# A change to a kernel

A Trainium2 kernel in raw Bass. Each change is traced through the code before it is run; then its result is given, and at the end why.

## The inputs

From the reference program:

~~~python
D_MODEL = 1024
BATCH = 1
SEQ = 1024
DEPTH = 1
DEC_BATCH = 8
DEC_SEQ = 8
PAST_LEN = 256
PAGE_SIZE = 128
N_MEM = 256
A_HEADS = 4
A_QK_DIM = 64
A_V_DIM = 128
A_WIDTH = A_HEADS * A_V_DIM
G_HEADS = 4
G_K_DIM = 64
G_V_DIM = 128
G_WIDTH = G_HEADS * G_V_DIM
G_GATE_RANK = 16
G_GATE_TAU = 16.0
M_HEADS = 4
M_DIM = 128
M_WIDTH = M_HEADS * M_DIM
BRANCH_WIDTH = 512
N_BRANCH = 3
Q_BLOCK = 128
GLA_CHUNK = 64
EPS = 1e-6
IN_SIZES = (A_HEADS * 2 * A_QK_DIM, A_HEADS * 2 * A_QK_DIM, A_WIDTH, A_WIDTH,
            G_HEADS * G_K_DIM, G_HEADS * G_K_DIM, G_WIDTH, G_WIDTH, G_GATE_RANK,
            M_WIDTH, M_WIDTH, N_BRANCH * D_MODEL)
IN_COLS = sum(IN_SIZES)
kernel_name = "hybrid_diffattn_gla_memory_decode_step"
_drawn_inputs = setup_inputs
def setup_inputs(seed: int = 0) -> dict:
    key = jax.random.key(seed)
    ks = jax.random.split(key, 32)
    f32 = jnp.float32
    n_pages = PAST_LEN // PAGE_SIZE
    used = DEC_BATCH * n_pages
    n_pool = used + max(1, used // 4)
    nrm = lambda k, shape, s: jax.random.normal(k, shape, f32) * s
    gain = lambda k, shape: 1.0 + 0.02 * jax.random.normal(k, shape, f32)
    page_table = jax.random.permutation(ks[0], n_pool)[:used].reshape(DEC_BATCH, n_pages).astype(jnp.int32)
    return {
        "x_prompt": nrm(ks[1], (BATCH, SEQ, D_MODEL), 1.0),
        "x_sample": nrm(ks[2], (DEC_BATCH, DEC_SEQ, D_MODEL), 1.0),
        "cache_k_a": nrm(ks[3], (DEPTH, n_pool, PAGE_SIZE, A_HEADS, 2 * A_QK_DIM), 1.0),
        "cache_v_a": nrm(ks[4], (DEPTH, n_pool, PAGE_SIZE, A_HEADS, A_V_DIM), 1.0),
        "page_table": page_table,
        "state_gla": nrm(ks[5], (DEPTH, DEC_BATCH, G_HEADS, G_K_DIM, G_V_DIM), 0.3),
        "cache_mem_k": nrm(ks[6], (DEPTH, DEC_BATCH, N_MEM, M_HEADS, M_DIM), 1.0),
        "cache_mem_v": nrm(ks[7], (DEPTH, DEC_BATCH, N_MEM, M_HEADS, M_DIM), 1.0),
        "mem_prompt": nrm(ks[8], (BATCH, N_MEM, D_MODEL), 1.0),
        "norm_x": gain(ks[9], (DEPTH, D_MODEL)),
        "w_in": nrm(ks[10], (DEPTH, D_MODEL, IN_COLS), D_MODEL ** -0.5),
        "g_qa": gain(ks[11], (DEPTH, A_QK_DIM)),
        "g_ka": gain(ks[12], (DEPTH, A_QK_DIM)),
        "lam": nrm(ks[13], (DEPTH, 4, A_QK_DIM), 0.1),
        "g_oa": gain(ks[14], (DEPTH, A_V_DIM)),
        "w_a2": nrm(ks[15], (DEPTH, G_GATE_RANK, G_HEADS * G_K_DIM), G_GATE_RANK ** -0.5),
        "b_a": nrm(ks[16], (DEPTH, G_HEADS * G_K_DIM), 0.1),
        "g_ob": gain(ks[17], (DEPTH, G_V_DIM)),
        "g_qm": gain(ks[18], (DEPTH, M_DIM)),
        "g_km": gain(ks[19], (DEPTH, M_DIM)),
        "norm_mem": gain(ks[20], (DEPTH, D_MODEL)),
        "w_mkv": nrm(ks[21], (DEPTH, D_MODEL, 2 * M_WIDTH), D_MODEL ** -0.5),
        "w_branch": nrm(ks[22], (DEPTH, N_BRANCH, BRANCH_WIDTH, D_MODEL), BRANCH_WIDTH ** -0.5),
        "w_o": nrm(ks[23], (DEPTH, D_MODEL, D_MODEL), D_MODEL ** -0.5),
    }
def setup_inputs(seed=0):
    import zlib
    import numpy as np
    out = dict(_drawn_inputs(seed))
    spreads = {}
    factors = {'g_qa': 8.0,
     'g_ka': 3.108,
     'lam': 8.0,
     'g_oa': 8.0,
     'g_ob': 8.0,
     'g_qm': 8.0,
     'g_km': 2.905,
     'norm_mem': 2.928}
    for name, (base, spread) in spreads.items():
        noise = np.random.default_rng([zlib.crc32(name.encode()), seed]).standard_normal(out[name].shape)
        drawn = base * np.exp(spread * noise) if base else spread * noise
        out[name] = __import__('jax').numpy.asarray(drawn.astype(out[name].dtype))
    for name, factor in factors.items():
        out[name] = (out[name] * factor).astype(out[name].dtype)
    return out
~~~

## The kernel

This version passes the check below. Parts that the changes do not touch are left out, as marked.

~~~python
import math
from contextlib import ExitStack
import numpy as np
import concourse.bass as bass
from concourse import mybir
F32 = mybir.dt.float32
F32R = mybir.dt.float32r
I32 = mybir.dt.int32
ALU = mybir.AluOpType
ACT = mybir.ActivationFunctionType
AX = mybir.AxisListType
P = 128
D = 1024
KD = D // P
NP_TOK, NS_TOK = 1024, 64
T = NP_TOK + NS_TOK
NMEM = 256
H = 4
W = 512
KW = W // P
NB = 8
QB = 8
# ... lines 23 to 29 left out
C_AQ, C_AK, C_AV, C_AZ = 0, 512, 1024, 1536
C_GQ, C_GK, C_GV, C_GZ, C_GR = 2048, 2304, 2560, 3072, 3584
C_MQ, C_MZ, C_GL = 3600, 4112, 4624
PT = NP_TOK // P
CH = [(0, 364), (364, 364), (728, 360)]
# ... lines 35 to 73 left out
    jobs, stage = [], {}
# ... lines 75 to 92 left out
JOBS, STAGE = heavy_jobs()
# ... lines 94 to 98 left out
    first, last = {}, {}
# ... lines 100 to 107 left out
        last[key] = n
    return [(key, last[key]) for key in first]
LOADS = ring_loads()
LOAD_OF = {key: i for i, (key, _) in enumerate(LOADS)}
# ... lines 112 to 141 left out
ROWS_TILE = lambda r: P if r < PT else NS_TOK
def parts_before(seq, n):
    return sum(1 for x in seq if x < n)
def hybrid_step(nc, x_prompt, x_sample, cache_k, cache_v, page_table, state_gla, mem_k, mem_v,
# ... lines 146 to 150 left out
    def sb(name, shape, dt=F32):
        return ctx.enter_context(nc.sbuf_tensor(name, shape, dt))
    def sem(name):
        return ctx.enter_context(nc.semaphore(name))
    xs = x_sample.rearrange("b q d -> (b q) d")
    NMT = NMEM // P
    TILES = [(mem_prompt[0, t * P:(t + 1) * P, :], P) for t in range(NMT)] + \
            [(x_prompt[0, t * P:(t + 1) * P, :], P) for t in range(PT)] + [(xs, NS_TOK)]
# ... lines 159 to 165 stand in the diff
            names = "abcd"[:len(shape)]
            return v.rearrange(f"p ({' '.join(names)}) -> p {' '.join(names)}",
                               **{c: s for c, s in zip(names, shape)})
        def at(off, shape):
            return shaped(arena[:, off:off + int(np.prod(shape))], shape)
        def part(name, off, shape):
            n = int(np.prod(shape))
            t = nc.alloc_sbuf_tensor_at(name, [P, n], F32R, offset=arena_base + 4 * off)
            return shaped(t[:, 0:n], shape)
        def pairs_of(name, places, width):
            return [part(f"{name}{i}_{x}", o + 2 * width * x, [2, width])
                    for i, (o, n) in enumerate(places) for x in range(n)]
        hT = at(0, [KD, T])
# ... lines 179 to 188 left out
        ring = [at(35072 + 2048 * i, [2048]) for i in range(2)]
        mkT, mv = at(39168, [H, NMEM]), at(39168 + 1024, [2, W])
        SCR = 41216
# ... lines 192 to 195 left out
        S = [at(SCR + 2048 * i, [2, NP_TOK]) for i in range(2)]
# ... lines 197 to 202 left out
        WIN = NS_TOK - QB + NS_TOK * H
# ... lines 204 to 209 left out
        lsig = at(GT, [2, T])
        gr = at(GT + 2176, [T])
        keep = at(GT + 3264, [T])
# ... lines 213 to 217 left out
        kdt = at(GT + 2816, [256])
        kdz = [at(GT + 3072 + 256 * i, [2, P]) for i in range(2)]
        att = at(GT + 3584, [H, P])
# ... lines 221 to 250 stand in the diff
        og = at(TAIL + 728 + 1024, [W])
        small = {k: sb("t_" + k, [P, tab[k].shape[1]]) for k in SMALL}
        ident, meanm = small["ident"], small["mean"]
        half_t, batch_t, comb_t = small["half"], small["batch"], small["comb"]
        gmask = small["gmask"][:, :].rearrange("p (l t) -> p l t", l=4)
        gx, gmem = sb("gx", [P, KD]), sb("gmem", [P, KD])
        gka_row, gkm_row = sb("gka_row", [P, 64]), sb("gkm_row", [P, P])
        ba_col = sb("ba_col", [P, 2])
        gcol = sb("gcol", [P, 4])
        GQA, GQM, GOA, GOB = range(4)
        eps = sb("eps", [P, 1])
# ... lines 262 to 273 left out
        hv_full = [sem("hv_full0"), sem("hv_full1")]
        hv_free = [sem("hv_free0"), sem("hv_free1")]
        ring_in = [sem("ring_in0"), sem("ring_in1")]
        tm_w = [sem(f"tm_w{i}") for i in range(7)]
        wo_in = sem("wo_in")
        first_in, consts_in = sem("first_in"), sem("consts_in")
        eps_ready, consts_ready = sem("eps_ready"), sem("consts_ready")
        x_loaded = [sem("x_loaded0"), sem("x_loaded1")]
        root_done, xn_done, xt_full, xt_done = (sem(k) for k in ("root_done", "xn_done", "xt_full", "xt_done"))
        sq_done, gsum_done, groot_done, nrm_done = (sem(k) for k in ("sq_done", "gsum_done", "groot_done", "nrm_done"))
        tr_full, tr_free = sem("tr_full"), sem("tr_free")
        rows_out = [sem("rows_out0"), sem("rows_out1")]
        out_done = sem("out_done")
        tanh_done = sem("tanh_done")
        dve_step, act_step = sem("dve_step"), sem("act_step")
        alibi_in, alibi_ready = sem("alibi_in"), sem("alibi_ready")
        sc_full, sc_read, nmx_ready, p_ready, a_ready = (sem(k) for k in ("sc_full", "sc_read", "nmx_ready", "p_ready", "a_ready"))
        pv_done = sem("pv_done")
        qpad_zero, qpad_ready, new_keys = sem("qpad_zero"), sem("qpad_ready"), sem("new_keys")
        tabs_in, pt_in = sem("tabs_in"), sem("pt_in")
        k_in, v_in = [sem("k_in0"), sem("k_in1")], [sem("v_in0"), sem("v_in1")]
        ktr_full, kts_copied = [sem("ktr_full0"), sem("ktr_full1")], [sem("kts_copied0"), sem("kts_copied1")]
        ss_full, ss_read = sem("ss_full"), sem("ss_read")
        gw_in, lg_full, lg_read, lsig_done, bb_ready = (sem(k) for k in ("gw_in", "lg_full", "lg_read", "lsig_done", "bb_ready"))
        gd_in, gd_exp, kd_ready, kdz_ready, u_full, st_ready = (sem(k) for k in ("gd_in", "gd_exp", "kd_ready", "kdz_ready", "u_full", "st_ready"))
        lv_in, lv_exp, lv_ready, at_full, masked, att_ready = (sem(k) for k in ("lv_in", "lv_exp", "lv_ready", "at_full", "masked", "att_ready"))
        st_in, st_out = [sem(f"st_in{i}") for i in range(3)], [sem(f"st_out{i}") for i in range(3)]
        vb_done, st_zero, bst_ready, bu_full = sem("vb_done"), sem("st_zero"), sem("bst_ready"), sem("bu_full")
        madd_done = sem("madd_done")
        m_full, m_max, m_exp, m_ready, om_full, mt_done = (sem(k) for k in ("m_full", "m_max", "m_exp", "m_ready", "om_full", "mt_done"))
        ats_zero, atsm_zero, otok_ready, os_full = sem("ats_zero"), sem("atsm_zero"), sem("otok_ready"), sem("os_full")
        qm_zero, qm_ready, ms_full = sem("qm_zero"), sem("qm_ready"), sem("ms_full")
# ... lines 306 to 311 stand in the diff
        o_full, o_free, osq_done, oroot_done, tail_done = (sem(k) for k in ("o_full", "o_free", "osq_done", "oroot_done", "tail_done"))
        def hv_wait_full(eng, n):
            eng.wait_ge(hv_full[n % 2], n // 2 + 1)
        def hv_wait_free(eng, n):
            eng.wait_ge(hv_free[n % 2], n // 2 + 1)
        def bc(ap, k):
            return ap.unsqueeze(2).to_broadcast([ap.shape[0], ap.shape[1], k])
        def norm_wait(eng, n):
            if JOBS[n][1] in ("k", "mk"):
                eng.wait_ge(nrm_done, KJ.index(n) + 1)
            else:
                hv_wait_free(eng, n)
        def nrm_of(n):
            return (nrmM if JOBS[n][1] == "mq" else nrm)[NJ.index(n) % 2]
        def tanh_reader(n):
            return n if JOBS[n][0] == "cols" else n + 1
        def slot_count(i):
# ... lines 329 to 335 stand in the diff
            x = NS_TOK - QB + NS_TOK * h - QB * b
            return buf[:, j, x:x + NS_TOK]
        def z_of(kind):
            return {"az": azT, "gz": gzT, "mz": mzT}[kind]
        def norm_dest(n):
            kind, r = JOBS[n][1], JOBS[n][2]
            dst = {"mk": mkT, "q": qT, "k": kT, "mq": mqT}[kind]
            rows = P if kind == "mk" else ROWS_TILE(r)
# ... lines 344 to 359 left out
        def _(pool):
            for n in STAGE["X"]:
                _, kind, r = JOBS[n]
# ... lines 363 to 368 left out
                elif kind in ("v", "mv"):
                    hv_wait_free(pool, n)
# ... lines 371 to 389 left out
            for x in range(2):
                pool.tensor_copy(kTsA[x][:, :, PAST:NSK], kT[:, :, NP_TOK:T]).then_inc(new_keys, 1)
# ... lines 392 to 395 left out
            pool.dma_start(gla_prompt[0, 0].rearrange("(k e) d v -> (e d) k v", e=2), St[(2 * PT) % 3])\
                .then_inc(st_out[(2 * PT) % 3], 16)
            for b in range(NB):
# ... lines 399 to 405 stand in the diff
            for h in range(H):
                if h:
                    pool.wait_ge(qm_ready, h)
                pool.tensor_copy(qpadM[:, h, :, 8 * h:8 * h + 8],
                                 mqT[:, h, NP_TOK:T].rearrange("p (b q) -> p b q", b=NB)).then_inc(qm_ready, 1)
            pool.wait_ge(qm_ready, H)
            for s in ("PB", "PM"):
                for n in STAGE[s]:
                    kind, br, f, c = JOBS[n]
                    if kind == "up":
                        x = 3 * KD * (br - 1) + 3 * f + c
                        c0, cw = CH[c]
                        hv_wait_free(pool, n)
                        if x:
                            pool.wait_ge(madd_done, x)
                        pool.tensor_tensor(out=merged[:, f, c0:c0 + cw], in0=merged[:, f, c0:c0 + cw],
                                           in1=tmp[x % 2][:, 0:cw], op=ALU.add).then_inc(madd_done, 1)
            for r in range(PT + 1):
                rows = ROWS_TILE(r)
                for j in range(2):
                    hv_wait_free(pool, STAGE["O"][2 * r + j])
                dst = y_prompt[0, r * P:(r + 1) * P, :] if r < PT else y_sample.rearrange("b q d -> (b q) d")
                pool.dma_start(dst, y_row[r % 2][0:rows, :]).then_inc(y_out[r % 2], 16)
        @block.sync
        def _(sp):
# ... lines 431 to 435 left out
            def load_slot(i):
                key, _ = LOADS[i]
                if i >= 2:
                    hv_wait_full(sp, LOADS[i - 2][1])
                slot, done = ring[i % 2], ring_in[i % 2]
                if key[0] == "pair":
                    _, br, f = key
                    c0 = C_GL + br * D + f * P
                    sp.dma_start(slot[:, 0:1024].rearrange("p (k n) -> p k n", k=KD),
                                 w_in[0, :, c0:c0 + P].rearrange("(k p) n -> p k n", p=P)).then_inc(done, 16)
                    sp.dma_start(slot[:, 1024:1536].rearrange("p (k n) -> p k n", k=KW),
                                 w_branch[0, br, :, f * P:(f + 1) * P].rearrange("(k p) n -> p k n", p=P))\
                        .then_inc(done, 16)
                else:
                    kind, f2 = key
                    c0 = {"az": C_AZ, "gq": C_GQ, "gk": C_GK, "gz": C_GZ, "gr": C_GR, "mz": C_MZ}[kind] + 256 * f2
                    wd = 16 if kind == "gr" else 256
                    sp.dma_start(slot[:, 0:KD * wd].rearrange("p (k n) -> p k n", k=KD),
                                 w_in[0, :, c0:c0 + wd].rearrange("(k p) n -> p k n", p=P)).then_inc(done, 16)
# ... lines 455 to 484 left out
            hv_wait_free(sp, STAGE["X"][-1])
# ... lines 486 to 492 left out
            sp.dma_start(new_t, tab["new"].rearrange("p (b t) -> p b t", b=NB)).then_inc(tabs_in, 16)
# ... lines 494 to 512 left out
            sp.wait_ge(pv_done, NU + NB)
            sp.dma_start(w_gv, w_in[0, :, C_GV:C_GV + W].rearrange("(k p) n -> p k n", p=P)).then_inc(tm_w[4], 16)
# ... lines 515 to 519 left out
            for b in range(NB):
# ... lines 521 to 523 left out
                else:
                    sp.wait_ge(st_out[x], 16 * (b // 3 + (x == 1)))
                sp.dma_start(St[x], state_gla[0, b].rearrange("(k e) d v -> (e d) k v", e=2))\
                    .then_inc(st_in[x], 16)
            MZ0 = LOAD_OF[("mz", 0)]
            load_slot(MZ0)
            load_slot(MZ0 + 1)
            for x in range(3):
                sp.wait_ge(st_out[x], 48)
# ... lines 533 to 557 stand in the diff
                if r >= 2:
                    hv_wait_free(sp, STAGE["O"][2 * (r - 2) + 1])
                src = x_prompt[0, r * P:(r + 1) * P, :] if r < PT else xs
                sp.dma_start(x_res[r % 2][0:ROWS_TILE(r), :], src).then_inc(xr_in[r % 2], 16)
            sp.wait_ge(y_out[0], 16 * ((PT + 2) // 2))
            sp.wait_ge(y_out[1], 16 * ((PT + 1) // 2))
            for x in range(3):
                sp.wait_ge(st_out[x], 48)
# ... lines 566 to 569 left out
        def _(pe):
# ... lines 571 to 573 left out
            def hv_begin(n):
                if n >= 2:
                    hv_wait_free(pe, n - 2)
# ... lines 577 to 582 left out
            def heavy(n):
# ... lines 584 to 586 left out
                if job[0] == "rows":
                    _, kind, r = job
                    i = {"mk": 0, "mv": 6, "q": 1, "k": 2, "v": 3, "gv": 4, "mq": 5}[kind]
                    pe.wait_ge(tm_w[i], 16)
                    rows = P if kind in ("mk", "mv") else ROWS_TILE(r)
                    if kind in ("mk", "mv"):
                        src, w = hT_mem, w_mem[:, :, W * (kind == "mv"):W * (kind == "mv") + W]
                    else:
                        src, w = hT, {1: wX[0], 2: wX[1], 3: wX[2], 4: w_gv, 5: w_mq}[i]
# ... lines 596 to 598 left out
                    for k in range(KD):
                        last = nc.tensor.matmul(bank[0:rows, :], src[:, k, r * P:r * P + rows],
                                                w[:, k, :], start=(k == 0), stop=(k == KD - 1))
# ... lines 602 to 608 stand in the diff
                        pe.wait_ge(mt_split, r - 1)
                        o = slice(j * W, (j + 1) * W)
                        last = split_product(bank[0:rows, :], [(m_hi[r % 2][:, k, 0:rows], m_lo[r % 2][:, k, 0:rows],
                                                                wo_hi[k // 2][:, k % 2, o], wo_lo[k // 2][:, k % 2, o]) for k in range(KD)])
# ... lines 613 to 619 stand in the diff
                    if job[0] == "cols":
                        i = LOAD_OF[(kind, f // 2)]
                        m = 16 if kind == "gr" else P
                        w = ring[i % 2][:, 0:KD * (16 if kind == "gr" else 256)].rearrange("p (k n) -> p k n", k=KD)
                        w = w[:, :, (f % 2) * P:(f % 2) * P + m]
                        src, kb, loads = hT, KD, 1 + i // 2
                    else:
                        i = LOAD_OF[("pair", kind, f)]
                        m = P
                        if job[0] == "gate":
                            w, src, kb = ring[i % 2][:, 0:1024].rearrange("p (k n) -> p k n", k=KD), hT, KD
                        else:
                            w = ring[i % 2][:, 1024:1536].rearrange("p (k n) -> p k n", k=KW)
# ... lines 633 to 644 stand in the diff
                        return
                    if job[0] == "up" and f == 0 and c == 0:
                        pe.wait_ge(*((tail_done, PT + 1), (tail_done, 2 * (PT + 1)), (mt_done, PT + 1))[kind])
                    for k in range(kb):
                        last = nc.tensor.matmul(bank[0:m, 0:cw], w[:, k, :], src[:, k, c0:c0 + cw],
# ... lines 650 to 662 left out
            def norm_transposes(n):
                _, rows = norm_dest(n)
# ... lines 665 to 679 left out
            def scores(u):
                i, h = u // H, u % H
                nk = (i + 1) * P
# ... lines 683 to 756 left out
            def tail_mean(k):
                n, _ = tail_of(k)
# ... lines 759 to 763 left out
            hv_wait_free(pe, STAGE["X"][-1])
# ... lines 765 to 805 left out
            for c, (c0, cw) in enumerate(CH):
                hv_wait_free(pe, STAGE["R"][c])
# ... lines 808 to 838 left out
            hv_wait_free(pe, STAGE["V"][-1])
# ... lines 840 to 902 left out
            def m_scores(i):
# ... lines 904 to 909 left out
                last.then_inc(m_full, 1)
# ... lines 911 to 936 left out
            def m_sample_scores(b):
                if b == 0:
                    pe.wait_ge(qm_ready, H)
# ... lines 940 to 959 left out
            pe.wait_ge(tr_free, TRN["norm", STAGE["Q"][-1]] + 1)
# ... lines 961 to 992 left out
        def _(act):
# ... lines 994 to 1000 left out
            def heavy(n):
                job = JOBS[n]
                bank = HV[n % 2]
                if job[0] == "rows":
                    _, kind, r = job
                    rows = P if kind in ("mk", "mv") else ROWS_TILE(r)
                    hv_wait_full(act, n)
                    if kind in NORMED:
                        m, g = NJ.index(n), W // NORMED[kind]
                        if m:
                            act.wait_ge(gsum_done, m)
                        nc.scalar.activation(sq[0:rows, :], bank[0:rows, :], ACT.Square).then_inc(sq_done, 1)
                        act.wait_ge(gsum_done, m + 1)
                        nc.scalar.activation(gstat[0:rows, 1, 0:g], gstat[0:rows, 0, 0:g], ACT.Sqrt,
                                             bias=eps[0:rows, :], scale=float(g) / W).then_inc(groot_done, 1)
                    else:
                        dst = {"v": vA, "mv": mv, "gv": gv}[kind][0:rows, r, :]
                        nc.scalar.copy(dst, bank[0:rows, :]).then_inc(hv_free[n % 2], 1)
                elif job[0] == "out":
                    return
                else:
                    _, kind, f, c = job
                    c0, cw = CH[c]
                    if job[0] == "up":
                        return
                    hv_wait_full(act, n)
                    if n in ZJ:
                        m = ZJ.index(n)
                        if m >= 2:
                            hv_wait_free(act, tanh_reader(ZJ[m - 2]))
                        out = nc.scalar.activation(tanh[m % 2][:, 0:cw], bank[:, 0:cw], ACT.Tanh, scale=0.5)
                        out.then_inc(hv_free[n % 2] if job[0] == "gate" else tanh_done, 1)
                    elif kind == "gr":
                        nc.scalar.copy(gr[0:16, c0:c0 + cw], bank[0:16, 0:cw]).then_inc(hv_free[n % 2], 1)
                    else:
                        dst, s = (gqT, 0.125) if kind == "gq" else (gkT, 1.0)
                        nc.scalar.mul(dst[:, f, c0:c0 + cw], bank[:, 0:cw], s).then_inc(hv_free[n % 2], 1)
            def row_stat(t):
# ... lines 1039 to 1044 left out
                nc.scalar.activation(rstat[0:n, 1:2], rstat[0:n, 0:1], ACT.Sqrt, bias=eps[0:n, :],
                                     scale=1.0 / D).then_inc(root_done, 1)
            def norm_evict(n):
# ... lines 1048 to 1051 left out
                if g is None:
                    nc.scalar.copy(dst, src).then_inc(tr_free, 1)
# ... lines 1054 to 1066 left out
            def tail_square(k):
                n, _ = tail_of(k)
# ... lines 1069 to 1072 left out
            def tail_root(k):
                n, _ = tail_of(k)
# ... lines 1075 to 1078 left out
            def exps(u):
                nk = (u // H + 1) * P
# ... lines 1081 to 1085 left out
            def weights_evict(u, g):
# ... lines 1087 to 1090 left out
                nc.scalar.copy(aT[u % 2][:, b0 * P:b1 * P], TR[:, 0:(b1 - b0) * P]).then_inc(tr_free, 1)
# ... lines 1092 to 1143 left out
            act.wait_ge(pv_done, NU + NB)
# ... lines 1145 to 1166 left out
            def decayed_evict(r):
# ... lines 1168 to 1171 left out
                nc.scalar.copy(kdt[0:n, :], TR[0:n, 0:256]).then_inc(tr_free, 1)
# ... lines 1173 to 1197 left out
            decayed_evict(PT)
            for n in jobs[1:]:
                heavy(n)
# ... lines 1201 to 1212 stand in the diff
                if i:
                    act.wait_ge(tr_full, TRN["m", i - 1, 1] + 1)
                b0 = 2 * (i % 2)
                for h in range(H):
                    last = nc.scalar.activation(Pm[:, h, :], sc_all[:, b0 + h // 2, NMEM * (h % 2):NMEM * (h % 2 + 1)],
                                                ACT.Exp, bias=nmx[:, h:h + 1], accum_out=psum_r[:, h:h + 1])
                last.then_inc(m_exp, 1)
            def m_evict(i, g):
                tr_wait("m", i, g)
                if i:
                    act.wait_ge(om_full, i)
                nc.scalar.copy(PmT[:, 4 * g:4 * g + 4, :], TR[:, :].rearrange("p (x t) -> p x t", x=4)).then_inc(tr_free, 1)
# ... lines 1225 to 1237 stand in the diff
                if b:
# ... lines 1239 to 1251 stand in the diff
                else:
                    act.wait_ge(atsm_zero, 1)
                for kb in range(2):
# ... lines 1255 to 1283 stand in the diff
                if r >= 4:
                    hv_wait_full(act, STAGE["O"][2 * (r - 2) + 1])
                    act.wait_ge(mt_split, r - 3)
                nc.scalar.copy(m_hi[r % 2][:, :, 0:n], merged[:, :, r * P:r * P + n]).then_inc(mt_high, 1)
        @block.vector
        def _(dve):
# ... lines 1290 to 1294 left out
            def heavy(n):
                job = JOBS[n]
                bank = HV[n % 2]
                if job[0] == "rows":
                    _, kind, r = job
# ... lines 1300 to 1316 left out
                    if n in KJ:
                        hv_wait_free(dve, n)
# ... lines 1319 to 1322 left out
                elif job[0] == "cols":
                    _, kind, f, c = job
                    if n not in ZJ:
                        return
                    c0, cw = CH[c]
                    m = ZJ.index(n)
                    dve.wait_ge(tanh_done, sum(1 for x in ZJ[:m + 1] if JOBS[x][0] == "cols"))
# ... lines 1330 to 1332 left out
                elif job[0] == "up":
                    _, br, f, c = job
                    c0, cw = CH[c]
                    hv_wait_full(dve, n)
                    hv_wait_free(dve, n - 1)
# ... lines 1338 to 1345 left out
                    nc.vector.scalar_tensor_tensor(out=out, in0=tanh[m % 2][:, 0:cw], scalar=1.0,
                                                   in1=bank[:, 0:cw], op0=ALU.add, op1=ALU.mult)                        .then_inc(hv_free[n % 2], 1)
                elif job[0] == "out":
                    _, r, j = job
                    rows = ROWS_TILE(r)
                    hv_wait_full(dve, n)
# ... lines 1352 to 1355 left out
                    nc.vector.tensor_tensor(out=y_row[r % 2][0:rows, j * W:(j + 1) * W], in0=bank[0:rows, :],
                                            in1=x_res[r % 2][0:rows, j * W:(j + 1) * W], op=ALU.add)                        .then_inc(hv_free[n % 2], 1)
# ... lines 1358 to 1396 left out
            def o_ready(k):
# ... lines 1398 to 1403 left out
                else:
                    dve.wait_ge(vb_done, NB)
            def tail_copy(k):
                n, _ = tail_of(k)
# ... lines 1408 to 1411 left out
            def sample_rows_copy(i, done, count):
                dve.wait_ge(done, count)
                nc.vector.tensor_copy((otok, otokM)[i][0:NS_TOK, :], OB[0:NS_TOK, :]).then_inc(otok_ready, 1)
            def tail_final(k, heads):
# ... lines 1416 to 1419 left out
                if h0 == 0:
                    dve.wait_ge(tr_free, TRN["mean", k] + 1)
                    if k <= PT:
                        c = min((k * P + n - 1) // CHW, 2)
                        for x in range(2):
                            hv_wait_free(dve, STAGE["A"][0] + KW * (c + 1) - 1 - x)
                    else:
                        hv_wait_free(dve, STAGE["Z"][-1])
# ... lines 1428 to 1434 left out
            def softmax_head(u):
                i, h = u // H, u % H
                nk = (i + 1) * P
# ... lines 1438 to 1450 left out
            def combine(u):
                nk = (u // H + 1) * P
# ... lines 1453 to 1490 left out
            hv_wait_full(dve, STAGE["X"][-1])
# ... lines 1492 to 1522 left out
            dve.wait_ge(pv_done, NU + NB)
# ... lines 1524 to 1542 left out
            def decay_start(r):
                n, L, b, _, _ = tile_views(r)
# ... lines 1545 to 1564 left out
            def level_operands(r, lc, L, ref, diag):
                n, _, b, q, kk = tile_views(r)
# ... lines 1567 to 1665 left out
            for b in range(NB):
# ... lines 1667 to 1670 left out
                state_step(St[(2 + b) % 3], St[(2 + b) % 3], b, 2 + b % 2, bst_ready)
                if b + 2 < NB:
                    split_keys(r, b % 2, 2 * PT + b + 2, batch_t[0:NS_TOK, b + 2:b + 3])
# ... lines 1674 to 1681 stand in the diff
                settle(nc.vector.reduce_max(mx[0:rows, 0:k], src, axis=AX.X))
                nc.vector.tensor_scalar(nmx[0:rows, 0:k], mx[0:rows, 0:k], -1.0, None, ALU.mult).then_inc(m_max, 1)
            def m_max_of(i):
                dve.wait_ge(m_full, i + 1)
                m_maxima(i, sc_all[:, 2 * (i % 2):2 * (i % 2) + 2, :].rearrange("p a n -> p (a n)")
                         .rearrange("p (h m) -> p h m", h=H), P, H)
            def m_weights(i):
                dve.wait_ge(m_exp, i + 1)
                settle(nc.vector.reciprocal(coef[:, :], psum_r[:, :]))
                for h in range(H):
                    last = nc.vector.tensor_scalar(Pm[:, h, :], Pm[:, h, :], coef[:, h:h + 1], None, ALU.mult)
                last.then_inc(m_ready, 1)
            def m_tail(k):
                n = ROWS_TILE(k)
# ... lines 1696 to 1700 left out
                nc.vector.scalar_tensor_tensor(out=z, in0=o_view(OB, n), scalar=0.25, in1=z, op0=ALU.mult,
                                               op1=ALU.mult).then_inc(mt_done, 1)
            m_max_of(0)
# ... lines 1704 to 1714 stand in the diff
                jobs = STAGE["PB"][3 * (PT + b):3 * (PT + b) + 3]
                dve.wait_ge(mtr_full[0], b + 1)
                if b:
# ... lines 1718 to 1762 stand in the diff
                    n = ROWS_TILE(r + 1)
                    dve.wait_ge(mt_high, r)
                    low(m_lo[(r + 1) % 2][:, :, 0:n], merged[:, :, (r + 1) * P:(r + 1) * P + n],
# ... lines 1766 to 1768 left out
_INS = ["x_prompt", "x_sample", "cache_k_a", "cache_v_a", "page_table", "state_gla", "cache_mem_k",
        "cache_mem_v", "mem_prompt", "norm_x", "w_in", "g_qa", "g_ka", "lam", "g_oa", "w_a2", "b_a",
        "g_ob", "g_qm", "g_km", "norm_mem", "w_mkv", "w_branch", "w_o"]
_OUTS = [(1, NP_TOK, D), (NB, QB, D), (1, 1, NP_TOK, H, P), (1, 1, NP_TOK, H, P),
         (1, NB, QB, H, P), (1, NB, QB, H, P), (1, 1, H, 64, P), (1, NB, H, 64, P),
# ... lines 1774 to 1782 left out
        args.append(nc.dram_tensor(name, a.shape, mybir.dt.from_np(a.dtype), kind="ExternalInput").ap())
# ... lines 1784 to 1792 left out
~~~

## The check

Each version is built for the chip and then run in the instruction-level simulator with its race detector on. The run must end, and the outputs must be finite and agree with the reference within bounds. A version can fail by a data race, a semaphore race, a deadlock, NaN or inf, wrong values, a read of memory that it has not written, or a refusal by the build. The simulator fills memory that was never written with NaN and refuses most reads of bytes that still belong to an earlier tile.

## Change 1, to the kernel above

~~~diff
--- before.py
+++ after.py
@@ -159,7 +159,7 @@
     NT = len(TILES)
     with ctx:
         arena_base = -(-nc.sbuf_base // 32) * 32
-        arena = sb("arena", [P, 51672])
+        arena = sb("arena", [P, 51928])
         def shaped(v, shape):
             if len(shape) == 1:
                 return v
@@ -221,30 +221,33 @@
         atm = at(8704 + 7 * T, [H, P])
         qe = at(GT + 4096, [2, 2, 2, P])
         St = [at(GT + 5120 + 256 * i, [2, P]) for i in range(3)]
-        Pm = at(SCR, [H, NMEM])
-        PmT = at(SCR + 1024, [8, P])
-        qpadM = at(SCR + 2048, [H, NB, 32])
-        w_mq = at(SCR + 4096, [KD, W])
-        kpageM = [at(SCR + 4096 + 1024 * i, [2, W]) for i in range(2)]
-        vpageM = [at(SCR + 6144 + 1024 * i, [2, W]) for i in range(2)]
-        kTsM = at(SCR + 3072, [H, NMEM])
-        PsM, aTsM = at(SCR, [NMEM]), at(SCR + 1024, [2, WIN])
-        otokM = at(39168, [W])
-        nrmM = [at(SCR + 512 * i, [W]) for i in range(2)]
-        h_hi = pairs_of("h_hi", [(22016, 2), (30720, 2)], T)
+        w_mq = at(SCR + 4352, [KD, W])
+        Pm = at(SCR + 4352, [H, NMEM])
+        PmT = at(SCR + 5376, [8, P])
+        qpadM = at(SCR + 6400, [H, NB, 32])
+        kpageM = [at(30720 + 1024 * i, [2, W]) for i in range(2)]
+        vpageM = [at(30720 + 2048 + 1024 * i, [2, W]) for i in range(2)]
+        PsM = at(30720 + 4096, [NMEM])
+        kTsM = at(SCR + 4352, [H, NMEM])
+        aTsM = at(SCR + 5376, [2, WIN])
+        TAIL = SCR + 8448
+        otokM = at(TAIL + 728, [W])
+        nrmM = [at(TAIL + 1240 + 512 * i, [W]) for i in range(2)]
+        h_hi = pairs_of("h_hi", [(22016, 2), (SCR, 2)], T)
         h_lo = pairs_of("h_lo", [(0, 4)], T)
         mz_hi, mz_lo = pairs_of("mz_hi", [(26368, 2)], T), pairs_of("mz_lo", [(17408, 2)], T)
-        wg_hi = [part(f"wg_hi{i}", 39168 + 1024 * i, [KD, P]) for i in range(2)]
+        wg_hi = [[part(f"wg_hi{i}_{x}", o + step * x, [KD // 2, P]) for x in range(2)]
+                 for i, (o, step) in enumerate(((35072 + 1536, 2048), (SCR + 7424, 512)))]
         wg_lo = [part(f"wg_lo{i}", 35072 + 2048 * i, [KD, P]) for i in range(2)]
         wu_lo = [part(f"wu_lo{i}", 35072 + 2048 * i + 1024, [KW, P]) for i in range(2)]
-        wu_hi = [part(f"wu_hi{i}", 35072 + 2048 * i + 1536, [KW, P]) for i in range(2)]
+        wu_hi = [part(f"wu_hi{i}", 39168 + 512 * i, [KW, P]) for i in range(2)]
         wo_hi, wo_lo = pairs_of("wo_hi", [(0, 4)], D), pairs_of("wo_lo", [(22016, 4)], D)
         m_hi = [part(f"m_hi{i}", 17408 + 1024 * i, [KD, P]) for i in range(2)]
         m_lo = [part(f"m_lo{i}", 17408 + 2048 + 1024 * i, [KD, P]) for i in range(2)]
-        w_out = at(SCR, [KD, D])
-        x_res = [at(30720 + 1024 * i, [D]) for i in range(2)]
-        y_row = [at(30720 + 2048 + 1024 * i, [D]) for i in range(2)]
-        TAIL = SCR + 8192
+        OUT_W = ((0, 4, 30720), (4, 3, SCR + 4352), (7, 1, 39168 + 1024))
+        w_out = [at(o + D * k, [D]) for _, n, o in OUT_W for k in range(n)]
+        x_res = [at(SCR + 1024 * i, [D]) for i in range(2)]
+        y_row = [at(SCR + 2048 + 1024 * i, [D]) for i in range(2)]
         tanh = [at(TAIL + CHW * i, [CHW]) for i in range(2)]
         sq = at(TAIL + 728, [W])
         rs_t = at(TAIL + 728 + 512, [W])
@@ -306,6 +309,7 @@
         km_in, vm_in = [sem("km_in0"), sem("km_in1")], [sem("vm_in0"), sem("vm_in1")]
         mtr_full, mts_copied = [sem("mtr_full0"), sem("mtr_full1")], [sem("mts_copied0"), sem("mts_copied1")]
         xr_in, y_out = [sem("xr_in0"), sem("xr_in1")], [sem("y_out0"), sem("y_out1")]
+        mz_split, h_high = sem("mz_split"), sem("h_high")
         mz_high, h_split, wh_high, w_split = (sem(k) for k in ("mz_high", "h_split", "wh_high", "w_split"))
         wo_high, wo_split, mt_high, mt_split = (sem(k) for k in ("wo_high", "wo_split", "mt_high", "mt_split"))
         lam_exp, lam_ready = sem("lam_exp"), sem("lam_ready")
@@ -329,7 +333,10 @@
             return 16 * sum(2 if LOADS[x][0][0] == "pair" else 1 for x in range(i % 2, i + 1, 2))
         def is_split(n):
             j = JOBS[n]
-            return (j[0] in ("gate", "up") and j[1] == 2 and j[2] >= 1) or (j[0] == "out" and j[1] >= 2)
+            return ((j[0] == "gate" and j[1] >= 1) or (j[0] == "up" and j[1] == 2 and j[2] >= 1)
+                    or (j[0] == "out" and j[1] >= 2))
+        def weights_number(br, f):
+            return KD * (br - 1) + f
         def batch_columns(buf, j):
             return buf[:, j, NS_TOK - QB:WIN].rearrange("p (h t) -> p h t", h=H)[:, :, 0:QB]
         def batch_window(buf, j, h, b):
@@ -399,7 +406,7 @@
                 pool.wait_ge(bst_ready, b + 1)
                 pool.dma_start(gla_sample[0, b].rearrange("(k e) d v -> (e d) k v", e=2), St[(2 + b) % 3])\
                     .then_inc(st_out[(2 + b) % 3], 16)
-            hv_wait_free(pool, STAGE["Q"][0])
+            hv_wait_full(pool, STAGE["Q"][-1])
             pool.memset(qpadM, 0.0).then_inc(qm_zero, 1)
             pool.wait_ge(qm_zero, 1)
             pool.wait_ge(tr_free, TRN["norm", STAGE["Q"][-1]] + 1)
@@ -533,25 +540,25 @@
             sp.dma_start(w_mq, w_in[0, :, C_MQ:C_MQ + W].rearrange("(k p) n -> p k n", p=P)).then_inc(tm_w[5], 16)
             load_slot(MZ0 + 2)
             load_slot(MZ0 + 3)
+            PB0 = LOAD_OF[("pair", 1, 0)]
+            for i in range(PB0 + 2, PB0 + 5):
+                load_slot(i)
+            sp.wait_ge(m_full, PT)
+            sp.wait_ge(qm_ready, H)
             for b in range(NB):
-                if b < 2:
-                    hv_wait_full(sp, STAGE["Q"][-1])
-                else:
+                if b >= 2:
                     sp.wait_ge(mtr_full[1], b - 1)
                 sp.dma_start(kpageM[b % 2], mem_k[0, b].rearrange("(g t) h d -> t g (h d)", g=2)).then_inc(km_in[b % 2], 16)
                 if b >= 2:
                     sp.wait_ge(om_full, PT + b - 1)
                 sp.dma_start(vpageM[b % 2], mem_v[0, b].rearrange("(g t) h d -> t g (h d)", g=2)).then_inc(vm_in[b % 2], 16)
-                if b == 1:
-                    for i in range(MZ0 + 4, MZ0 + 4 + 4):
-                        load_slot(i)
-                if b in (2, 3):
-                    load_slot(MZ0 + 6 + b)
-            load_slot(MZ0 + 10)
-            load_slot(MZ0 + 11)
+                if b in (1, 2, 4, 6):
+                    load_slot(PB0 + {1: 5, 2: 6, 4: 7, 6: 8}[b])
+            load_slot(PB0 + 9)
             sp.wait_ge(om_full, PT + NB)
-            sp.dma_start(w_out, w_o[0].rearrange("(k p) n -> p k n", p=P)).then_inc(wo_in, 16)
-            for i in range(MZ0 + 12, len(LOADS)):
+            for k0, nk, o in OUT_W:
+                sp.dma_start(at(o, [nk, D]), w_o[0, k0 * P:(k0 + nk) * P].rearrange("(k p) n -> p k n", p=P))                    .then_inc(wo_in, 16)
+            for i in range(PB0 + 10, len(LOADS)):
                 load_slot(i)
             hv_wait_full(sp, STAGE["PM"][-1])
             for r in range(PT + 1):
@@ -602,7 +609,7 @@
                 elif job[0] == "out":
                     _, r, j = job
                     rows = ROWS_TILE(r)
-                    pe.wait_ge(wo_in, 16)
+                    pe.wait_ge(wo_in, 16 * len(OUT_W))
                     pe.wait_ge(madd_done, 2 * 3 * KD)
                     if is_split(n):
                         pe.wait_ge(wo_split, KD)
@@ -613,7 +620,7 @@
                     else:
                         for k in range(KD):
                             last = nc.tensor.matmul(bank[0:rows, :], merged[:, k, r * P:r * P + rows],
-                                                    w_out[:, k, j * W:(j + 1) * W], start=(k == 0), stop=(k == KD - 1))
+                                                    w_out[k][:, j * W:(j + 1) * W], start=(k == 0), stop=(k == KD - 1))
                 else:
                     _, kind, f, c = job
                     c0, cw = CH[c]
@@ -633,12 +640,15 @@
                             src, kb = (azT, gzT, mzT)[kind], KW
                     pe.wait_ge(ring_in[i % 2], slot_count(i))
                     if is_split(n):
-                        pe.wait_ge(w_split, f)
-                        pe.wait_ge(h_split, c + 1)
                         t, gate = slice(c0, c0 + cw), job[0] == "gate"
-                        high, low = ((wg_hi, wg_lo) if gate else (wu_hi, wu_lo))
+                        pe.wait_ge(w_split, weights_number(kind, f) + 1)
+                        if gate:
+                            pe.wait_ge(h_split, (c0 + cw + P - 1) // P)
+                        else:
+                            pe.wait_ge(mz_split, c + 1)
                         last = split_product(bank[:, 0:cw], [
-                            (high[i % 2][:, k, :], low[i % 2][:, k, :],
+                            (wg_hi[f % 2][k // 4][:, k % 4, :] if gate else wu_hi[i % 2][:, k, :],
+                             (wg_lo if gate else wu_lo)[i % 2][:, k, :],
                              (h_hi if gate else mz_hi)[k // 2][:, k % 2, t],
                              (h_lo if gate else mz_lo)[k // 2][:, k % 2, t]) for k in range(kb)])
                         last.then_inc(hv_full[n % 2], 1)
@@ -1201,12 +1211,36 @@
             tail_square(2 * PT + 1)
             heavy(STAGE["MZ"][0])
             tail_root(2 * PT + 1)
-            for n in list(STAGE["MZ"])[1:]:
+            for k, n in enumerate(list(STAGE["MZ"])[1:]):
                 heavy(n)
+                if k < KD:
+                    if k == KD // 2:
+                        for x in range(3):
+                            act.wait_ge(st_out[x], 48)
+                    nc.scalar.copy(h_hi[k // 2][:, k % 2, :], hT[:, k, :]).then_inc(h_high, 1)
+            def high_weights(br, f):
+                i = LOAD_OF[("pair", br, f)]
+                slot = ring[i % 2]
+                act.wait_ge(ring_in[i % 2], slot_count(i))
+                if (br, f) == (1, 1):
+                    hv_wait_full(act, STAGE["Q"][-1])
+                for x in range(2):
+                    last = nc.scalar.copy(wg_hi[f % 2][x], slot[:, 512 * x:512 * (x + 1)]
+                                          .rearrange("p (k n) -> p k n", k=KD // 2))
+                if br == 2 and f:
+                    last = nc.scalar.copy(wu_hi[i % 2], slot[:, 1024:1536].rearrange("p (k n) -> p k n", k=KW))
+                last.then_inc(wh_high, 1)
+            def branch(n):
+                heavy(n)
+                kind, br, f, c = JOBS[n]
+                if kind == "up" and c == 0 and (br, f) != (2, KD - 1):
+                    high_weights(*((br, f + 1) if f + 1 < KD else (2, 0)))
             for n in STAGE["Q"]:
                 heavy(n)
                 if n - 1 in NJ:
                     norm_evict(n - 1)
+                if n == STAGE["Q"][2]:
+                    high_weights(1, 0)
             norm_evict(STAGE["Q"][-1])
             def m_exps(i):
                 act.wait_ge(m_max, i + 1)
@@ -1225,13 +1259,13 @@
             m_exps(0)
             for i in range(PT):
                 jobs = STAGE["PB"][3 * i:3 * i + 3]
-                heavy(jobs[0])
+                branch(jobs[0])
                 m_evict(i, 0)
-                heavy(jobs[1])
+                branch(jobs[1])
                 m_evict(i, 1)
                 if i + 1 < PT:
                     m_exps(i + 1)
-                heavy(jobs[2])
+                branch(jobs[2])
             for b in range(NB):
                 jobs = STAGE["PB"][3 * (PT + b):3 * (PT + b) + 3]
                 act.wait_ge(mtr_full[1], b + 1)
@@ -1239,13 +1273,13 @@
                     act.wait_ge(ms_full, b)
                 nc.scalar.copy(kTsM[:, :, P:2 * P], sc_all[:, 1, :].rearrange("p (h t) -> p h t", h=H))\
                     .then_inc(mts_copied[1], 1)
-                heavy(jobs[0])
+                branch(jobs[0])
                 act.wait_ge(m_max, PT + b + 1)
                 if b:
                     act.wait_ge(tr_full, TRN["ms", b - 1] + 1)
                 nc.scalar.activation(PsM[0:32, :], sc_all[0:32, 2, 0:NMEM], ACT.Exp, bias=nmx[0:32, 0:1],
                                      accum_out=psum_r[0:32, 0:1]).then_inc(m_exp, 1)
-                heavy(jobs[1])
+                branch(jobs[1])
                 tr_wait("ms", b)
                 if b:
                     act.wait_ge(om_full, PT + b)
@@ -1255,29 +1289,20 @@
                     last = nc.scalar.copy(batch_columns(aTsM, kb),
                                           TR[:, 32 * kb:32 * kb + 32].rearrange("p (h q) -> p h q", h=H))
                 last.then_inc(tr_free, 1)
-                nc.scalar.copy(h_hi[b // 2][:, b % 2, :], hT[:, b, :])
-                heavy(jobs[2])
-            def high_weights(f):
-                i = LOAD_OF[("pair", 2, f)]
-                slot = ring[i % 2]
-                act.wait_ge(ring_in[i % 2], slot_count(i))
-                nc.scalar.copy(wg_hi[i % 2], slot[:, 0:1024].rearrange("p (k n) -> p k n", k=KD))
-                nc.scalar.copy(wu_hi[i % 2], slot[:, 1024:1536].rearrange("p (k n) -> p k n", k=KW))                    .then_inc(wh_high, 1)
+                branch(jobs[2])
             for n in STAGE["PM"]:
                 kind, _, f, c = JOBS[n]
-                heavy(n)
+                branch(n)
                 if kind == "up" and f == 0:
                     hv_wait_full(act, n)
                     t = slice(CH[c][0], CH[c][0] + CH[c][1])
                     for x in range(KW // 2):
                         last = nc.scalar.copy(mz_hi[x][:, :, t], mzT[:, 2 * x:2 * x + 2, t])
                     last.then_inc(mz_high, 1)
-                if kind == "up" and c == 0 and f + 1 < KD:
-                    high_weights(f + 1)
             hv_wait_full(act, STAGE["PM"][-1])
-            act.wait_ge(wo_in, 16)
+            act.wait_ge(wo_in, 16 * len(OUT_W))
             for k in range(KD):
-                nc.scalar.copy(wo_hi[k // 2][:, k % 2, :], w_out[:, k, :]).then_inc(wo_high, 1)
+                nc.scalar.copy(wo_hi[k // 2][:, k % 2, :], w_out[k]).then_inc(wo_high, 1)
             act.wait_ge(madd_done, 2 * 3 * KD)
             for r in range(2, PT + 1):
                 n = ROWS_TILE(r)
@@ -1674,8 +1699,36 @@
             tail_copy(2 * PT + 1)
             heavy(STAGE["MZ"][0])
             tail_final(2 * PT + 1, (0, H))
-            for n in list(STAGE["MZ"])[1:] + list(STAGE["Q"]):
+            for n in list(STAGE["MZ"])[1:]:
                 heavy(n)
+            def low(out, whole, high):
+                return nc.vector.tensor_tensor(out=out, in0=whole, in1=high.bitcast(F32), op=ALU.subtract)
+            def low_weights(br, f):
+                i = LOAD_OF[("pair", br, f)]
+                slot = ring[i % 2]
+                dve.wait_ge(wh_high, weights_number(br, f) + 1)
+                for x in range(2):
+                    last = low(wg_lo[i % 2][:, 4 * x:4 * x + 4, :], slot[:, 512 * x:512 * (x + 1)]
+                               .rearrange("p (k n) -> p k n", k=KD // 2), wg_hi[f % 2][x])
+                if br == 2 and f:
+                    last = low(wu_lo[i % 2], slot[:, 1024:1536].rearrange("p (k n) -> p k n", k=KW), wu_hi[i % 2])
+                last.then_inc(w_split, 1)
+            def branch(n):
+                heavy(n)
+                kind, br, f, c = JOBS[n]
+                if kind == "up" and c == 0 and (br, f) != (2, KD - 1):
+                    low_weights(*((br, f + 1) if f + 1 < KD else (2, 0)))
+            dve.wait_ge(h_high, KD)
+            for r, n in enumerate(STAGE["Q"]):
+                heavy(n)
+                if r == PT:
+                    hv_wait_full(dve, n)
+                t = slice(r * P, r * P + ROWS_TILE(r))
+                for x in range(KD // 2):
+                    last = low(h_lo[x][:, :, t], hT[:, 2 * x:2 * x + 2, t], h_hi[x][:, :, t])
+                last.then_inc(h_split, 1)
+                if r == 2:
+                    low_weights(1, 0)
             def m_maxima(i, src, rows, k):
                 if i:
                     dve.wait_ge(m_exp, i)
@@ -1704,11 +1757,11 @@
             for i in range(PT):
                 jobs = STAGE["PB"][3 * i:3 * i + 3]
                 m_weights(i)
-                heavy(jobs[0])
+                branch(jobs[0])
                 if i + 1 < PT:
                     m_max_of(i + 1)
-                heavy(jobs[1])
-                heavy(jobs[2])
+                branch(jobs[1])
+                branch(jobs[2])
                 m_tail(i)
             nc.vector.memset(aTsM, 0.0).then_inc(atsm_zero, 1)
             for b in range(NB):
@@ -1718,45 +1771,32 @@
                     dve.wait_ge(ms_full, b)
                 nc.vector.tensor_copy(kTsM[:, :, 0:P], sc_all[:, 0, :].rearrange("p (h t) -> p h t", h=H))\
                     .then_inc(mts_copied[0], 1)
-                heavy(jobs[0])
+                branch(jobs[0])
                 dve.wait_ge(ms_full, b + 1)
                 m_maxima(PT + b, sc_all[0:32, 2, 0:NMEM], 32, 1)
                 dve.wait_ge(m_exp, PT + b + 1)
                 settle(nc.vector.reciprocal(coef[0:32, 0:1], psum_r[0:32, 0:1]))
                 nc.vector.tensor_scalar(PsM[0:32, :], PsM[0:32, :], coef[0:32, 0:1], None, ALU.mult).then_inc(m_ready, 1)
-                heavy(jobs[1])
-                heavy(jobs[2])
+                branch(jobs[1])
+                branch(jobs[2])
             sample_rows_copy(1, om_full, PT + NB)
             m_tail(PT)
-            def low(out, whole, high):
-                return nc.vector.tensor_tensor(out=out, in0=whole, in1=high.bitcast(F32), op=ALU.subtract)
-            def low_weights(f):
-                i = LOAD_OF[("pair", 2, f)]
-                slot = ring[i % 2]
-                dve.wait_ge(wh_high, f)
-                low(wg_lo[i % 2], slot[:, 0:1024].rearrange("p (k n) -> p k n", k=KD), wg_hi[i % 2])
-                last = low(wu_lo[i % 2], slot[:, 1024:1536].rearrange("p (k n) -> p k n", k=KW), wu_hi[i % 2])
-                last.then_inc(w_split, 1)
             for n in STAGE["PM"]:
                 kind, _, f, c = JOBS[n]
-                heavy(n)
+                branch(n)
                 if kind == "up" and f == 0:
                     t = slice(CH[c][0], CH[c][0] + CH[c][1])
-                    for x in range(KD // 2):
-                        low(h_lo[x][:, :, t], hT[:, 2 * x:2 * x + 2, t], h_hi[x][:, :, t])
                     dve.wait_ge(mz_high, c + 1)
                     for x in range(KW // 2):
                         last = low(mz_lo[x][:, :, t], mzT[:, 2 * x:2 * x + 2, t], mz_hi[x][:, :, t])
-                    last.then_inc(h_split, 1)
-                if kind == "up" and c == 0 and f + 1 < KD:
-                    low_weights(f + 1)
+                    last.then_inc(mz_split, 1)
             for k in range(KD // 2):
                 dve.wait_ge(wo_high, k + 1)
-                low(wo_lo[k // 2][:, k % 2, :], w_out[:, k, :], wo_hi[k // 2][:, k % 2, :]).then_inc(wo_split, 1)
+                low(wo_lo[k // 2][:, k % 2, :], w_out[k], wo_hi[k // 2][:, k % 2, :]).then_inc(wo_split, 1)
             heavy(STAGE["O"][0])
             for k in range(KD // 2, KD):
                 dve.wait_ge(wo_high, k + 1)
-                low(wo_lo[k // 2][:, k % 2, :], w_out[:, k, :], wo_hi[k // 2][:, k % 2, :]).then_inc(wo_split, 1)
+                low(wo_lo[k // 2][:, k % 2, :], w_out[k], wo_hi[k // 2][:, k % 2, :]).then_inc(wo_split, 1)
             heavy(STAGE["O"][1])
             for r in range(1, PT + 1):
                 if r < PT:
~~~

### Trace

1. Hunks in order.
- Arena grows from 51672 to 51928 columns.
- The layout moves `w_mq`, `Pm`, `PmT`, `qpadM`, `kTsM`, `aTsM` to SCR+4352 and up; pages and `PsM` to 30720; `otokM`, `nrmM` into the tail area; half of `h_hi` to SCR; `wg_hi`, `wu_hi`, `w_out`, `x_res`, `y_row` and TAIL also move.
- New semaphores are `mz_split` and `h_high`.
- `is_split` now takes every gate with br >= 1.
- Pool waits for Q's last full before `qpadM` is cleared.
- SP reorders ring loads and splits `w_out` into three DMAs.
- PE waits 48 on `wo_in`, and uses new split waits and operands.
- ACT writes `h_hi` in MZ, and weight highs one pair ahead.
- DVE writes `h_lo` in Q and weight lows one pair ahead.

2. Ranges, with SCR = 41216. `h_hi` is two pairs at 22016..26368 and two at SCR..SCR+4352. `w_mq` takes SCR+4352..+8448. Inside it: `Pm` +4352..5376, `PmT` to 6400, `qpadM` to 7424, odd `wg_hi` 7424..8448. `aTsM` is 2*312 = 624 columns, 5376..6000. TAIL = SCR+8448 = 49664, and `og` ends at 49664+2264 = 51928, exactly the arena. Growth is 1 KiB; the other tensors are partly hidden, so the total cannot be formed. This leaves a small risk.

3. Load numbering. Old SP code loads MZ0+2.. right after the two mz slots, and the new ranges PB0+2..4, 5, 6, 7, 8, 9, 10.. cover everything once if PB0 = MZ0+2. The old sequence MZ0+4..7, 8, 9, 10, 11, 12.. has the same shape. Each job group of three gives 48 PB jobs: six per f (gate, up for each of three c).

4. Does `h_hi` overwrite live data in MZ? The first copy follows ACT `heavy(MZ[1])`, which waits `hv_full`; PE matmuls complete in program order, so all earlier PE reads are over. The previous owner of 22016 is in left-out lines. The old kernel overwrote it only in the sample loop. The new wait `m_full >= PT` plus `qm_ready` before pages go to 30720 points to `mqT` at 30720, not at 22016. For k >= 4 the target is the GLA scratch: `act.wait_ge(st_out[x], 48)`. The DMAs are one prompt store on slot 1 and samples 2,0,1,2,0,1,2,0, giving three each, so 48 is reached. ACT's MZ[5] also waited for DVE's reader of MZ[3], which follows `tail_final`. The printed lines order it.

5. `h_lo` is the same bytes as `hT`. Who still reads whole `hT`? MZ and Q matmuls, and the `h_hi` copies. DVE first waits `h_high >= 8`; eleven MZ passes give k = 0..7, eight increments. In Q, r=0 lowers columns 0..127 after `heavy(n)`. Its exact waits are in left-out lines, but the normalised row comes from that job's bank. r=8 lowers 1024..1087 after `hv_wait_full`. Later Q tiles read other columns. All gates in PB and PM are now split, so no reader of whole `hT` remains.

6. Gate waits on `h_split`: c=0 ends at 364 and gives 3; c=1 ends at 728 and gives 6; c=2 ends at 1088 and gives 9. Nine increments exist, all before PB on DVE. Ups of br 2, f >= 1 wait `mz_split` c+1, incremented in PM at f=0: three.

7. Weight counts. `weights_number` is 8(br-1)+f. The highs run (1,0) at Q[2], then (1,1)..(1,7), (2,0)..(2,7); DVE follows the same order, (1,0) at r == 2. PE wants number+1: 1 for the first, 16 for the last. Both match. At Q[2], ACT needs slot PB0, which SP issues once MZ0's last job is full. There is no cycle.

8. Is `wg_hi` overwritten while read? ACT's `heavy` returns at once for an up, so the guard is `ring_in` for pair f+1. That load waits `hv_full` of the last job of pair f-1, the last pair to read the same parity. (2,0) reuses (1,6)'s buffer and its load waits for (1,6). (1,1) lands on `w_mq`, closed by `hv_wait_full(act, STAGE["Q"][-1])`. Even `wg_hi` sits in columns 1536..2048 of both slots; mz loads fill those, but their matmuls are over by Q[2], and pair loads write only 0..1536.

9. `wg_lo`, `wu_lo` are in place in the slot. DVE waits `wh_high` after ACT has read; PE waits `w_split`; the next load waits for PE. Unsplit br 1 ups read 1024..1536, untouched because lows there are taken only for `br == 2 and f`. `wu_hi` replaces `mkT` at 39168 first for (2,1), after PB0+7's last job, so prompt scores are done.

10. Deadlock in the sample loop? At b=0 ACT wants PB0+5; SP issues it after pages 0 and 1, which need `m_full` 8 and `qm_ready` 4, and after f=3. At b=2 it wants PB0+6: SP needs `mtr_full[1]` 1, `om_full` PT+1 and f=4's end in b=1. At b=4 PB0+7 needs `om_full` PT+3, which is b=2's. At b=6 PB0+8 needs PT+5, b=4's, and f=6's end in b=5. Each is older than its consumer. PB0+9 needs f=7's end and is wanted in PM. The PE lines are left out, but requirements lag one or two trips, and nothing points to a cycle.

11. `kTsM` now overlaps `Pm`, a new overlap. DVE's b=0 copy follows `m_tail(7)`, which reads the finished output product of tile 7, hence after the transposes of `Pm`. ACT's half follows `m_evict(7,1)`, whose `tr_wait` means PE has read all of `Pm`. `aTsM` over `PmT` is covered by the same `m_tail`. `PsM` over the end of `mqT`: ACT waits `m_max` PT+1, behind sample scores that need `qm_ready` H.

12. `qpadM` over `w_mq`: Pool's wait moved to Q's last full. `Pm` is first written after `m_full` 1, behind all Q matmuls. `nrmM` over `rs_t`/`og`: DVE writes it after `tail_final(2*PT+1)`, and m tails read OB directly. `otokM` over `sq`: Q's squares were summed long before.

13. `w_out` goes to 30720..34816, SCR+4352..7424 and 40192..41216, after `om_full` PT+NB; pages, keys, weights and `mv` are spent. The last rows index 7, so 4+3+1 = 8 pieces. `16 * len(OUT_W)` = 48 is the full sum, so no partial count passes. `x_res`/`y_row` cover SCR..+4096, after PM's last full, when `h_hi` is dead. `wo_hi` over `h_lo` and `wo_lo` over `h_hi`/`mz_hi` sit behind the same wait. Printed uses of `w_out` are all converted.

14. Operands: ACT copies and DVE subtracts stay in SBUF, with the same forms as existing splits. More gates use split products, the same arithmetic as br 2 already had.

15. Weighing: no fault is found. The riskiest new access is the in-place `h_lo` write during Q, closed by the `h_high` wait, each Q job's own bank dependence and `hv_wait_full(dve, n)`. The remaining doubt is the hidden layout at 22016 and the space total. The forecast is a pass.

Verdict before the run: it passes the check (chance of passing: 82 in 100).

### Result

The version passed the check.

## Why change 1 passed

A near version failed with a data race:

~~~text
RaceCondition: Single-core race (core 0)
WRITE(arena) without proper synchronization with prior op WRITE(arena) that updates ring_in1 to 208, but this WRITE only waited on ring_in1 >= 192. Both are SDMA packets (numbered per (queue, engine) ring, over the whole run, in the order their producers registered them): prior is packets on HWDGE queue of SP (qSPDynamicHW) engines 0,1,2,3,4,5,6,7,8,9,10,11,12,13,14,15 (#107 on engine 0); current is packets on HWDGE queue of SP (qSPDynamicHW) engines 0,1,2,3,4,5,6,7,8,9,10,11,12,13,14,15 (#111 on engine 0): same ring (engine 0), but no packet from #107 up to (not including) #111 carries DMB or [cut]
[cut]
~~~

From that version to this one:

~~~diff
--- before.py
+++ after.py
@@ -542,5 +542,5 @@
             load_slot(MZ0 + 3)
             PB0 = LOAD_OF[("pair", 1, 0)]
-            for i in range(PB0, PB0 + 5):
+            for i in range(PB0 + 2, PB0 + 5):
                 load_slot(i)
             sp.wait_ge(m_full, PT)
~~~

The easiest place to break is the count of ring loads. `load_slot(MZ0)` to `load_slot(MZ0 + 3)` already load the two `mz` slots (512 columns, 256 each) and the first two pairs, since `PB0` is MZ0 + 2. The line that keeps it right is `for i in range(PB0 + 2, PB0 + 5)`: each pair is issued once, so `slot_count(i)` equals what `ring_in` really holds.

The near version's `range(PB0, PB0 + 5)` issues those two pairs again. Each repeat adds 32 to its slot's semaphore, while `slot_count` does not change. Every later wait on that slot can then be met one pair too early. The repeat itself is unguarded too: its `hv_wait_full(sp, LOADS[i - 2][1])` is the wait that the pair's first load already passed, so SP may refill a slot whose previous load is not known to have landed. The message shows the missing wait: the prior write raises `ring_in1` to 208, and the later write is backed only by 192. It names no load numbers, so which pair collided is only likely: successive fills of slot 1, in or after the repeated loads. The rule comes from the message and the DMA page: two DMAs on one queue are not ordered, and only the full count says that data landed.

The trace in hindsight. The forecast was right. Step 3 decided it: the ranges cover each load once "if PB0 = MZ0+2". The step left that as a condition; the printed code supports it, as 512 `mz` columns make two 256-column loads, though the lines that order `LOADS` are left out. It did not say that a repeat would also shift every later `slot_count` wait by 32. Steps 4, 5 and 10 rested partly on left-out lines (owners of 22016, waits inside DVE's `heavy`, PE's sample order), and step 2 left the SBUF total open. The pass settles the space doubt and, for the simulator, those order doubts; it settles nothing about the chip.

To carry over. When a change re-cuts the loads of a ring whose waits use a computed count, list every load index issued across all ranges and check that each appears exactly once, since a repeat lets later waits on that slot pass early.
